# A change to a kernel

A Trainium2 kernel in Tile for eight cores. Each change is traced through the code before it is run; then its result is given, and at the end why.

## The inputs

From the reference program:

~~~python
D_MODEL = 2048
BATCH = 1
SEQ = 256
DEPTH = 2
N_MIXERS = 2
EPS = 1e-6
CONV_WIDTH = 4
SSD_EXPAND = 2
SSD_D_INNER = SSD_EXPAND * D_MODEL
SSD_HEAD_DIM = 64
SSD_HEADS = SSD_D_INNER // SSD_HEAD_DIM
SSD_GROUPS = 8
SSD_HEADS_PER_GROUP = SSD_HEADS // SSD_GROUPS
SSD_D_STATE = 128
SSD_CHUNK = 128
SSD_BC_WIDTH = SSD_GROUPS * SSD_D_STATE
SSD_CONV_DIM = SSD_D_INNER + 2 * SSD_BC_WIDTH
SSD_PROJ = SSD_D_INNER + SSD_CONV_DIM + SSD_HEADS
ML_D_INNER = 2 * D_MODEL
ML_HEADS = 8
ML_V_DIM = ML_D_INNER // ML_HEADS
ML_QK_DIM = ML_V_DIM // 2
ML_QK_WIDTH = 2 * ML_HEADS * ML_QK_DIM
ML_CHUNK = 64
ML_PROJ = ML_QK_WIDTH + 3 * ML_D_INNER + 2 * ML_HEADS
N_SSD = (DEPTH + 1) // 2
N_ML = DEPTH // 2
kernel_name = "hybrid_ssd_mlstm_adaln_trunk"
F32 = jnp.float32
~~~

The reference program's inputs, by name, type and shape, before any split over the cores:

~~~text
x: bfloat16 [1, 256, 2048]
c: bfloat16 [1, 2048]
norm_w: bfloat16 [2, 2048]
ada_w: bfloat16 [2, 2048, 6144]
ada_b: bfloat16 [2, 6144]
ssd_w_in: bfloat16 [1, 2048, 10304]
ssd_conv_w: bfloat16 [1, 4, 6144]
ssd_conv_b: bfloat16 [1, 6144]
ssd_dt_bias: bfloat16 [1, 64]
ssd_a_log: bfloat16 [1, 64]
ssd_d: bfloat16 [1, 64]
ssd_norm_w: bfloat16 [1, 4096]
ssd_w_out: bfloat16 [1, 4096, 2048]
ml_w_in: bfloat16 [1, 2048, 16400]
ml_conv_w: bfloat16 [1, 4, 4096]
ml_conv_b: bfloat16 [1, 4096]
ml_igate_b: bfloat16 [1, 8]
ml_fgate_b: bfloat16 [1, 8]
ml_norm_w: bfloat16 [1, 4096]
ml_w_out: bfloat16 [1, 4096, 2048]
final_norm_w: bfloat16 [2048]
~~~

## The kernel

This version passes the check below.

~~~python
from concourse import mybir
import concourse.bass as bass
BF = mybir.dt.bfloat16
F32 = mybir.dt.float32
AF = mybir.ActivationFunctionType
ALU = mybir.AluOpType
AX = mybir.AxisListType
ALL = ("core_a", "core_b", "hbm")
GROUPS = [list(range(8))]
EPS = 1e-6
def input_shard_spec():
    return {
        "ssd_w_out": (None, ALL, None),
        "ml_w_out": (None, ALL, None),
        "ssd_norm_w": (None, ALL),
        "ml_norm_w": (None, ALL),
        "ssd_dt_bias": (None, ALL),
        "ssd_a_log": (None, ALL),
        "ssd_d": (None, ALL),
        "ml_igate_b": (None, ALL),
        "ml_fgate_b": (None, ALL),
    }
def kernel(tc, ins, outs):
    nc = tc.nc
    pe, act, dve, pool, sp = nc.tensor, nc.scalar, nc.vector, nc.gpsimd, nc.sync
    ds = bass.ds
    pid = nc.sync.partition_id()
    apid = nc.scalar.partition_id()
    gpid = nc.gpsimd.partition_id()
    vpid = nc.vector.partition_id()
    import contextlib
    stack = contextlib.ExitStack()
    with stack:
        cst = stack.enter_context(tc.sbuf_pool(name="cst", bufs=1))
        wp = stack.enter_context(tc.sbuf_pool(name="wp", bufs=12))
        psA = stack.enter_context(tc.psum_pool(name="psA", bufs=3))
        psM = stack.enter_context(tc.psum_pool(name="psM", bufs=2))
        psY = stack.enter_context(tc.psum_pool(name="psY", bufs=1))
        psS = stack.enter_context(tc.psum_pool(name="psS", bufs=2))
        def acc_t():
            return psA.tile([128, 4, 128], F32, name="acc")
        def mm_t():
            return psM.tile([128, 512], F32, name="mm")
        def sm_t():
            return psS.tile([128, 512], F32, name="sm")
        def wchunk():
            return wp.tile([128, 16, 256], BF, name="wch")
        def t_(shape, dt, name, tag=None):
            return cst.tile(shape, dt, name=name, tag=tag or name)
        def tt(out, a, b, op):
            return dve.tensor_tensor(out=out, in0=a, in1=b, op=op)
        def sts(out, a, s, op0, b, op1):
            return dve.scalar_tensor_tensor(out=out, in0=a, scalar=s, in1=b, op0=op0, op1=op1)
        ET = mybir.EngineType
        stack.enter_context(tc.manual_schedule(engines={ET.PE, ET.Activation, ET.DVE, ET.SP}))
        identf = t_([128, 128], F32, "identf")
        dve.memset(identf[:], 1.0)
        pool.affine_select(out=identf[:], in_=identf[:], compare_op=ALU.is_equal, fill=0.0, base=0,
                           pattern=[[-1, 128]], channel_multiplier=1)
        onesb = t_([128, 128], BF, "onesb")
        dve.memset(onesb[:], 1.0)
        onesf = t_([128, 128], F32, "onesf")
        dve.memset(onesf[:], 1.0)
        zeror = t_([1, 128], F32, "zeror")
        dve.memset(zeror[:], 0.0)
        tri = t_([128, 256], F32, "tri")
        dve.memset(tri[:], 1.0)
        pool.affine_select(out=tri[:], in_=tri[:], compare_op=ALU.is_ge, fill=0.0, base=0,
                           pattern=[[1, 256]], channel_multiplier=-1)
        negm = t_([128, 128], BF, "negm")
        dve.memset(negm[:], 0.0)
        pool.affine_select(out=negm[:], in_=negm[:], compare_op=ALU.is_ge, fill=-1e30, base=0,
                           pattern=[[1, 128]], channel_multiplier=-1)
        i3 = t_([72, 8], BF, "i3")
        dve.memset(i3[:], 0.0)
        nhalf = t_([128, 1], F32, "nhalf")
        dve.memset(nhalf[:], -0.5)
        xpre = t_([128, 6, 259], BF, "xpre", "xpre")
        dve.memset(xpre[:, :, 0:3], 0.0)
        a3 = t_([72, 256], BF, "a3")
        dve.memset(a3[:], 0.0)
        rows2 = t_([64, 128], BF, "rows2")
        dve.memset(rows2[:], 0.0)
        rowsE = t_([16, 128], BF, "rowsE")
        dve.memset(rowsE[:], 0.0)
        aWb = t_([128, 16, 40], BF, "aWb", "xdt")
        dve.memset(aWb[:], 0.0)
        ones8 = t_([8, 256], F32, "ones8", "xa")
        dve.memset(ones8[:], 1.0)
        rows = t_([128, 128], BF, "rows")
        dve.memset(rows[:], 0.0)
        crow = t_([16, 128], BF, "crow")
        act.dma_start(out=crow[:], in_=ins["c"].rearrange("b (k f) -> (b k) f", f=128))
        ab = ins["ada_b"].rearrange("l (s c) -> l s c", s=3)
        def ada_bias(l):
            act.dma_start(out=rowsE[0:6, :],
                          in_=ab[l, :, ds(apid * 256, 256)].rearrange("s (j f) -> s j f", f=128))
        ada_bias(0)
        act.dma_start(out=rowsE[6:10, :], in_=ins["norm_w"][:, ds(apid * 256, 256)].rearrange("l (j f) -> l j f", f=128))
        brow = t_([1, 536], BF, "brow")
        act.dma_start(out=brow[0:1, 0:8], in_=ins["ssd_dt_bias"][0:1, :])
        act.dma_start(out=brow[0:1, 8:16], in_=ins["ssd_a_log"][0:1, :])
        act.dma_start(out=brow[0:1, 16:24], in_=ins["ssd_d"][0:1, :])
        xt = [t_([128, 2048], BF, "xt%d" % h, "hT%d" % h) for h in range(2)]
        xv = ins["x"][0].rearrange("(t p) d -> p t d", p=128)
        sp.dma_start(out=xt[0][:], in_=xv[:, 0, :])
        ada = [ins["ada_w"][l].rearrange("(k p) c -> p k c", p=128) for l in range(2)]
        def load_ada(l, s, parts=4):
            w = wchunk()
            n = 16 // parts
            for h in range(parts):
                last = sp.dma_start(out=w[:, n * h:n * h + n, :],
                                    in_=ada[l][:, n * h:n * h + n, ds(pid * 256 + s * 2048, 256)])
            return w
        w_sc0 = load_ada(0, 1)
        w_sh0 = load_ada(0, 0)
        sp.dma_start(out=xt[1][:], in_=xv[:, 1, :])
        pool.dma_start(out=rows[16:32, :], in_=ins["ssd_conv_w"][0, :, ds(gpid * 512, 512)].rearrange("k (j f) -> k j f", f=128))
        cwb = ins["ssd_conv_w"][0, :, 4096:6144].rearrange("k (b c) -> b k c", b=2)
        pool.dma_start(out=rows[32:40, :], in_=cwb[:, :, ds(gpid * 128, 128)])
        pool.dma_start(out=rows[40:42, :], in_=ins["ssd_conv_b"][0, 4096:6144].rearrange("(b c) -> b c", b=2)[:, ds(gpid * 128, 128)])
        pool.dma_start(out=brow[0:1, 24:536], in_=ins["ssd_conv_b"][0:1, ds(gpid * 512, 512)])
        pool.dma_start(out=rows[42:46, :], in_=ins["ssd_norm_w"].rearrange("l (j f) -> (l j) f", f=128))
        xo = t_([32, 2048], BF, "xo", "eBB")
        for h in range(2):
            pool.dma_start(out=xo[16 * h:16 * h + 16, :], in_=ins["x"][0, ds(gpid * 16 + 128 * h, 16), :])
        def dep(inst, on, sync, reason):
            nm = lambda x: getattr(x, "ins", x)
            tc.add_manual_dep(nm(inst), nm(on).name, mybir.DependencyInfo(
                mybir.DependencyClass.Sync if sync else mybir.DependencyClass.NoSync, mybir.DependencyReason.DATA), reason=reason)
        Wi = ins["ssd_w_in"][0].rearrange("(k p) c -> p k c", p=128)
        Wm = ins["ml_w_in"][0].rearrange("(k p) c -> p k c", p=128)
        w_dt = t_([128, 16, 8], BF, "w_dt")
        sp.dma_start(out=w_dt[:], in_=Wi[:, :, ds(pid * 8 + 10240, 8)])
        def load_cols(W, off, stride):
            w = wchunk()
            for h in range(4):
                lds.append(sp.dma_start(out=w[:, 4 * h:4 * h + 4, :], in_=W[:, 4 * h:4 * h + 4, ds(pid * stride + off, 256)]))
            return w
        lds = []
        w_x = [load_cols(Wi, 4096 + 256 * i, 512) for i in range(2)]
        ident = t_([128, 128], BF, "ident")
        dve.tensor_copy(ident[:], identf[:])
        tiny = t_([1, 2], F32, "tiny")
        def preload(f):
            act.activation(tiny[0:1, 0:1], nhalf[0:1, 0:1], f)
        cs = t_([16, 128], F32, "cs")
        act.activation(cs[:], crow[:], AF.Silu)
        ps = sm_t()
        pe.matmul(ps[:, 0:16], cs[:], identf[0:16, 0:16], start=True, stop=True)
        c2 = t_([128, 16, 2], BF, "c2")
        dve.tensor_copy(c2[:, :, 0], ps[:, 0:16])
        tt(c2[:, :, 1], ps[:, 0:16], c2[:, :, 0], ALU.subtract)
        def gemv(ps, off, w):
            for j in range(2):
                for k in range(16):
                    o = 2 * (off + j)
                    pe.matmul(ps[:, o:o + 2], w[:, k, j * 128:(j + 1) * 128], c2[:, k, :], start=(k == 0), stop=(k == 15))
        def exchange(dst, src, stream, **kw):
            with tc.collective(replica_groups=GROUPS, shared_outs=[dst], sems=1, stream=stream) as cc:
                inc = cc.remote_dma_broadcast_einops(dst, src, remote_sem=cc.sems[0], **kw)
                cc.wait_inc(cc.sems[0], inc, acquire=[dst])
                return cc.last_trigger
        def fold2(out, ps, n, bias):
            v = ps[:, 0:2 * n].rearrange("p (c two) -> p c two", two=2)
            tt(out, v[:, :, 0], bias, ALU.add)
            tt(out, out, v[:, :, 1], ALU.add)
        powx = []
        ssx = t_([128, 2], F32, "ssx")
        rx = t_([128, 2], F32, "rx")
        xTr = t_([128, 16, 256], BF, "xTr", "s2")
        xnT = [[t_([128, 8, 128], F32, "xnT%d%d" % (h, i), "n%d%d" % (h, i)) for i in range(2)] for h in range(2)]
        rbs = [t_([128, 128], F32, "rb%d" % h) for h in range(2)]
        def colscale(out, col, n=128):
            dg = t_([128, 128], F32, "dg")
            dve.tensor_scalar(out=dg[0:n, 0:n], in0=identf[0:n, 0:n], scalar1=col, scalar2=None, op0=ALU.mult)
            pe.matmul(out, onesf[0:n, :], dg[0:n, 0:n], start=True, stop=True)
        def x_square(h):
            junk = t_([128, 2048], BF, "junk", ("eAA", "eAB")[h])
            act.activation(junk[:], xt[h][:], AF.Square, accum_out=ssx[:, h:h + 1])
        def x_rstd(h):
            dve.tensor_scalar(out=ssx[:, h:h + 1], in0=ssx[:, h:h + 1], scalar1=1.0 / 2048, scalar2=EPS, op0=ALU.mult, op1=ALU.add)
            powx.append(pool.tensor_tensor(out=rx[:, h:h + 1], in0=ssx[:, h:h + 1], in1=nhalf[:], op=ALU.pow))
        def x_bcast(h):
            ps = sm_t()
            colscale(ps[:, 0:128], rx[:, h:h + 1])
            dve.tensor_copy(rbs[h][:], ps[:, 0:128])
        def x_tr(h, kk, eng):
            ps = mm_t()
            for k2 in range(4):
                k = 4 * kk + k2
                pe.matmul(ps[:, 128 * k2:128 * k2 + 128], xt[h][:, k * 128:k * 128 + 128], ident[:], start=True, stop=True)
            v = ps[:].rearrange("p (a b) -> p a b", a=4)
            o = xTr[:, 4 * kk:4 * kk + 4, 128 * h:128 * h + 128]
            if eng is act:
                act.copy(o, v)
            else:
                dve.tensor_copy(o, v)
        def x_norm(h, kks=range(4)):
            for kk in kks:
                tt(xnT[h][kk // 2][:, 4 * (kk % 2):4 * (kk % 2) + 4, :], xTr[:, 4 * kk:4 * kk + 4, 128 * h:128 * h + 128],
                   rbs[h][:].unsqueeze(1).to_broadcast([128, 4, 128]), ALU.mult)
        x_square(0)
        x_tr(0, 0, dve)
        x_tr(0, 1, dve)
        x_rstd(0)
        x_tr(0, 2, act)
        x_tr(0, 3, act)
        m0 = t_([128, 4], F32, "m0")
        M0 = t_([128, 8, 4], F32, "M0")
        ps = sm_t()
        pe.matmul(ps[:, 0:16], rowsE[:], ident[0:16, 0:16], start=True, stop=True)
        prm = t_([128, 16], F32, "prm")
        dve.tensor_copy(prm[:], ps[:, 0:16])
        psm = sm_t()
        gemv(psm, 2, w_sc0)
        x_bcast(0)
        gemv(psm, 0, w_sh0)
        x_norm(0, [0, 1])
        fold2(m0[:], psm, 4, prm[:, 0:4])
        sts(m0[:, 2:4], m0[:, 2:4], 1.0, ALU.add, prm[:, 6:8], ALU.mult)
        trig0 = exchange(M0[:], m0[:], "m0", repeat="R p f -> S p R f")
        for p_ in powx:
            dep(trig0, p_, False, "token norms before the exchange")
        dep(lds[2], trig0, True, "loads behind the modulation exchange")
        x_square(1)
        x_rstd(1)
        x_norm(0, [2, 3])
        for b in range(3):
            dve.tensor_copy(i3[32 * b:32 * b + 8, :], ident[32 * b:32 * b + 8, 32 * b:32 * b + 8])
        sel8 = t_([8, 8, 16], BF, "sel8")
        dve.tensor_copy(sel8[:], ident[0:8, 0:8].unsqueeze(2).to_broadcast([8, 8, 16]))
        for kk in range(2):
            x_tr(1, kk, act)
        prsT = t_([128, 32], F32, "prs")
        prs = prsT[:]
        hb = t_([128, 8], F32, "hb")
        hcol = t_([8, 2], F32, "hcol")
        dgx = t_([128, 4, 4, 128], BF, "dgx", "dg_c")
        def prs_make():
            ps = sm_t()
            pe.matmul(ps[:, 0:32], rows[0:64, :], ident[0:64, 16:48], start=True, stop=True)
            pe.matmul(ps[:, 32:40], onesb[0:1, :], brow[0:1, 16:24], start=True, stop=True)
            for i in range(2):
                pe.matmul(ps[0:8, 40 + i:41 + i], brow[0:1, 8 * i:8 * i + 8], onesb[0:1, 0:1], start=True, stop=True)
            dve.tensor_copy(prsT[:], ps[:, 0:32])
            dve.tensor_copy(hb[:], ps[:, 32:40])
            dve.tensor_copy(hcol[:], ps[0:8, 40:42])
        def dg_build(js, eng):
            return [eng.tensor_scalar(out=dgx[:, j, k, :], in0=ident[:], scalar1=prs[:, 4 * k + j:4 * k + j + 1], scalar2=None, op0=ALU.mult)
                    for j in js for k in range(4)]
        prs_make()
        warm = psY.tile([128, 4, 128], F32, name="yps")
        def warm_up(n):
            for _ in range(n):
                pe.matmul(warm[:], ident[:], negm[:].unsqueeze(1).to_broadcast([128, 4, 128]), start=True, stop=True)
        warm_up(4)
        w_bc = wchunk()
        Wbc = Wi[:, :, 8192:10240].rearrange("p k (b c) -> p k b c", b=2)
        for hf in range(2):
            for b in range(2):
                sp.dma_start(out=w_bc[:, 8 * hf:8 * hf + 8, 128 * b:128 * b + 128], in_=Wbc[:, 8 * hf:8 * hf + 8, b, ds(pid * 128, 128)])
        w_z = [load_cols(Wi, 256 * i, 512) for i in range(2)]
        def load_wout(name):
            Wo = ins[name][0].rearrange("(k p) d -> p k d", p=128)
            res = []
            for i in range(2):
                w = wp.tile([128, 4, 1024], BF, name="wch")
                for h in range(4):
                    sp.dma_start(out=w[:, h, :], in_=Wo[:, h, 1024 * i:1024 * i + 1024])
                res.append(w)
            return res
        sp.dma_start(out=rows2[0:6, :], in_=ab[1, :, ds(pid * 256, 256)].rearrange("s (j f) -> s j f", f=128))
        for qk in range(2):
            sp.dma_start(out=rows2[6 + 8 * qk:14 + 8 * qk, :],
                           in_=ins["ml_conv_w"][0, :, ds(pid * 256 + 2048 * qk, 256)].rearrange("k (j f) -> k j f", f=128))
        mcb = ins["ml_conv_b"][0].rearrange("(q c) -> q c", q=2)
        sp.dma_start(out=rows2[22:26, :], in_=mcb[:, ds(pid * 256, 256)].rearrange("q (j f) -> q j f", f=128))
        sp.dma_start(out=rows2[26:30, :], in_=ins["ml_norm_w"].rearrange("l (j f) -> (l j) f", f=128))
        gbr = t_([1, 2], BF, "gbr")
        sp.dma_start(out=gbr[0:1, 0:1], in_=ins["ml_igate_b"][0:1, :])
        sp.dma_start(out=gbr[0:1, 1:2], in_=ins["ml_fgate_b"][0:1, :])
        w_o1 = load_wout("ssd_w_out")
        w_a1 = [load_ada(0, 2)] + [load_ada(1, s) for s in range(2)]
        iq = len(lds)
        w_q = load_cols(Wm, 0, 256)
        w_k = load_cols(Wm, 2048, 256)
        wgr = t_([128, 16, 16], BF, "wgr")
        sp.dma_start(out=wgr[:], in_=Wm[:, :, 16384:16400])
        w_v = [load_cols(Wm, 4096 + 256 * i, 512) for i in range(2)]
        w_og = [load_cols(Wm, 8192 + 256 * i, 512) for i in range(2)]
        w_mz = [load_cols(Wm, 12288 + 256 * i, 512) for i in range(2)]
        w_o2 = load_wout("ml_w_out")
        w_g1 = load_ada(1, 2)
        fnr = t_([8, 256], BF, "fnr")
        sp.dma_start(out=fnr[:], in_=ins["final_norm_w"].rearrange("(b f) -> b f", f=256))
        Acol = t_([8, 1], F32, "Acol")
        DI = t_([128, 8, 128], BF, "DI")
        def di_make():
            for h in range(8):
                dve.tensor_scalar(out=DI[:, h, :], in0=ident[:], scalar1=hb[:, h:h + 1], scalar2=None, op0=ALU.mult)
        xres = t_([128, 16, 32], BF, "xres")
        hT = [t_([128, 16, 128], BF, "hT_%d" % h, "hT%d" % h) for h in range(2)]
        def make_h(h, engs):
            for k in range(16):
                eng = engs[k % len(engs)]
                r, j = k // 2, k % 2
                o = hT[h][:, k, :]
                if eng is act:
                    act.activation(o, xnT[h][k // 8][:, k % 8, :], AF.Identity, scale=M0[:, r, 2 + j:3 + j], bias=M0[:, r, j:j + 1])
                else:
                    x_ = eng.tensor_scalar(out=o, in0=xnT[h][k // 8][:, k % 8, :], scalar1=M0[:, r, 2 + j:3 + j],
                                           scalar2=M0[:, r, j:j + 1], op0=ALU.mult, op1=ALU.add)
                    if eng is pool:
                        last = x_
            return last
        aW = t_([128, 16, 8], F32, "aW", "sqo")
        sh2 = t_([128, 16, 2], BF, "sh2")
        tt(aW[:].rearrange("p (r j) c -> p r j c", j=2), w_dt[:].rearrange("p (r j) c -> p r j c", j=2),
           M0[:, :, 2:4].unsqueeze(3).to_broadcast([128, 8, 2, 8]), ALU.mult)
        HE = [dve, act, dve, act, dve, dve, act, dve, pool, act, dve, pool, dve, act, dve, pool]
        ph = make_h(0, HE)
        for i_ in dg_build([0, 1, 2, 3], pool):
            dep(i_, ph, False, "h first")
        dve.tensor_copy(aWb[:, :, 0:8], aW[:])
        tt(aWb[:, :, 32:40], aW[:], aWb[:, :, 0:8], ALU.subtract)
        dve.tensor_copy(sh2[:, :, 0].rearrange("p (r j) -> p r j", j=2), M0[:, :, 0:2])
        tt(sh2[:, :, 1].rearrange("p (r j) -> p r j", j=2), M0[:, :, 0:2], sh2[:, :, 0].rearrange("p (r j) -> p r j", j=2), ALU.subtract)
        preload(AF.Softplus)
        def dt_mm():
            psd = sm_t()
            psc = sm_t()
            for k in range(16):
                pe.matmul(psd[0:40, 0:256], aWb[:, k, :], xTr[:, k, :], start=(k == 0), stop=(k == 15))
            for k in range(16):
                pe.matmul(psc[0:8, 0:2], w_dt[:, k, :], sh2[:, k, :], start=(k == 0), stop=(k == 15))
            return psd, psc
        dtc = t_([8, 1], F32, "dtc")
        dlo = t_([8, 256], F32, "dlo", "rsum")
        dtr = t_([8, 256], F32, "dtr", "cvb")
        avr = t_([8, 256], F32, "avr", "x1_0")
        acs = t_([8, 256], F32, "acs", "x1_1")
        dts = t_([128, 2, 8], F32, "dts")
        amid = t_([8, 256], BF, "amid")
        ares = t_([8, 2, 256], F32, "ares", "cvq")
        na3 = t_([72, 256], BF, "na3", "xb")
        def proj(w, h_of):
            ps = acc_t()
            for j in range(2):
                for k in range(16):
                    pe.matmul(ps[:, j, :], w[:, k, 128 * j:128 * j + 128], h_of(k), start=(k == 0), stop=(k == 15))
            return ps[:, 0:2, :]
        def h1(h):
            return lambda k: hT[h][:, k, :]
        bc = t_([128, 2, 256], BF, "bc")
        xs = t_([128, 2, 512], BF, "xs")
        xdt = t_([128, 2, 512], BF, "xdt")
        gTs = [t_([128, 4, 128], BF, "gT%d" % h) for h in range(2)]
        fbs = [t_([128, 128], F32, "fb%d" % h) for h in range(2)]
        Md = {}
        Ed = {}
        BLK = {"AA": (0, 0), "AB": (0, 1), "BB": (1, 1)}
        def dt_rest(psd, psc):
            act.copy(dlo[:], psd[32:40, 0:256])
            tt(dtc[:], psc[0:8, 0:1], hcol[:, 0:1], ALU.add)
            tt(dtc[:], psc[0:8, 1:2], dtc[:], ALU.add)
            tt(dlo[:], psd[0:8, 0:256], dlo[:], ALU.add)
            for t in range(2):
                tt(dlo[:, 128 * t:128 * t + 128], dlo[:, 128 * t:128 * t + 128], rbs[t][0:8, :], ALU.mult)
            act.activation(dtr[:], dlo[:], AF.Softplus, bias=dtc[:])
            act.activation(Acol[:], hcol[:, 1:2], AF.Exp)
        def av_make():
            dve.tensor_scalar(out=avr[:], in0=dtr[:], scalar1=Acol[:], scalar2=-1.0, op0=ALU.mult, op1=ALU.mult)
            dve.tensor_tensor_scan(out=acs[:], data0=ones8[:], data1=avr[:], initial=0.0, op0=ALU.mult, op1=ALU.add)
            dve.tensor_copy(a3[0:8, :], acs[:])
            tt(ares[:, 0, :], acs[:], a3[0:8, :], ALU.subtract)
            dve.tensor_copy(amid[:], ares[:, 0, :])
            dve.tensor_copy(a3[32:40, :], ares[:, 0, :])
            tt(ares[:, 1, :], ares[:, 0, :], amid[:], ALU.subtract)
            dve.tensor_copy(a3[64:72, :], ares[:, 1, :])
            dve.tensor_scalar(out=na3[:], in0=a3[:], scalar1=-1.0, scalar2=None, op0=ALU.mult)
        def dts_make():
            ps = sm_t()
            for t in range(2):
                pe.matmul(ps[:, 8 * t:8 * t + 8], dtr[:, 128 * t:128 * t + 128], identf[0:8, 0:8], start=True, stop=True)
            dve.tensor_copy(dts[:], ps[:, 0:16].rearrange("p (t h) -> p t h", t=2))
        def e_blk(nm):
            sb, tb = BLK[nm]
            E_ = t_([128, 8, 128], F32, "E" + nm, "e" + nm)
            for q in range(2):
                ps = mm_t()
                v = ps[:].rearrange("p (a b) -> p a b", a=4)
                pe.matmul(v, na3[:, 128 * sb:128 * sb + 128], i3[:, 4 * q:4 * q + 4].unsqueeze(2).to_broadcast([72, 4, 128]),
                          start=True, stop=False, skip_group_check=True)
                for i in range(4):
                    h = 4 * q + i
                    pe.matmul(v[:, i, :], i3[:, h:h + 1].to_broadcast([72, 128]), a3[:, 128 * tb:128 * tb + 128],
                              start=False, stop=(i == 3 and sb != tb), skip_group_check=True)
                if sb == tb:
                    pe.matmul(v, ident[:], negm[:].unsqueeze(1).to_broadcast([128, 4, 128]),
                              start=False, stop=True, skip_group_check=True)
                act.activation(E_[:, 4 * q:4 * q + 4, :], v, AF.Exp)
            Ed[nm] = E_
        def xres_make():
            ps = mm_t()
            for k in range(16):
                pe.matmul(ps[:, 32 * k:32 * k + 32], xo[:, 128 * k:128 * k + 128], ident[0:32, 0:32], start=True, stop=True)
            act.copy(xres[:].rearrange("p a b -> p (a b)"), ps[:])
        def rms_col(pcol, extra=None):
            col = t_([128, 1], F32, "rcol")
            if extra is None:
                dve.tensor_scalar(out=col[:], in0=pcol, scalar1=1.0 / 512, scalar2=EPS, op0=ALU.mult, op1=ALU.add)
            else:
                sts(col[:], pcol, 1.0 / 512, ALU.mult, extra, ALU.add)
            pool.tensor_tensor(out=col[:], in0=col[:], in1=nhalf[:], op=ALU.pow)
            return col
        def conv(out, src, t0, w, b):
            dve.tensor_scalar(out=out[0], in0=src[0][:, t0:t0 + 128], scalar1=w[0][0], scalar2=b[0], op0=ALU.mult, op1=ALU.add)
            dve.tensor_scalar(out=out[1], in0=src[1][:, t0:t0 + 128], scalar1=w[1][0], scalar2=b[1], op0=ALU.mult, op1=ALU.add)
            for k in range(1, 4):
                for i in range(2):
                    sts(out[i], src[i][:, t0 + k:t0 + k + 128], w[i][k], ALU.mult, out[i], ALU.add)
        def s_x(i, h):
            ps = proj(w_x[i], h1(h))
            act.copy(xpre[:, 2 * i:2 * i + 2, 3 + 128 * h:131 + 128 * h], ps)
        def s_xconv(h):
            t0 = 128 * h
            pc = mm_t()
            pe.matmul(pc[:], onesb[0:1, :], brow[0:1, 24:536], start=True, stop=False, skip_group_check=True)
            for j in range(4):
                for k in range(4):
                    pe.matmul(pc[:, 128 * j:128 * j + 128], xpre[:, j, t0 + k:t0 + k + 128], dgx[:, j, k, :],
                              start=False, stop=(j == 3 and k == 3), skip_group_check=True)
            act.activation(xs[:, h, :], pc[:], AF.Silu)
        def s_xdt(h):
            tt(xdt[:, h, :].rearrange("p (h c) -> p h c", h=8), xs[:, h, :].rearrange("p (h c) -> p h c", h=8),
               dts[:, h, :].unsqueeze(2).to_broadcast([128, 8, 64]), ALU.mult)
        def s_bc(h):
            t0 = 128 * h
            ps = proj(w_bc, h1(h))
            act.copy(xpre[:, 4:6, 3 + t0:131 + t0], ps)
        def s_bcconv(h):
            t0 = 128 * h
            cv = t_([128, 2, 128], F32, "cvb")
            conv([cv[:, b, :] for b in range(2)], [xpre[:, 4 + b] for b in range(2)], t0,
                 [[prs[:, 16 + 4 * b + k:17 + 4 * b + k] for k in range(4)] for b in range(2)], [prs[:, 24 + b:25 + b] for b in range(2)])
            act.activation(bc[:, :, t0:t0 + 128], cv[:], AF.Silu)
        def s_cb(h):
            t0 = 128 * h
            for nm in (["AA"] if h == 0 else ["AB", "BB"]):
                sb = BLK[nm][0]
                pc = mm_t()
                pe.matmul(pc[:, 0:128], bc[:, 0, 128 * sb:128 * sb + 128], bc[:, 1, t0:t0 + 128], start=True, stop=True)
                cb = t_([128, 128], F32, "cb" + nm)
                dve.tensor_copy(cb[:], pc[:, 0:128])
                M = t_([128, 8, 128], BF, "M" + nm)
                for q in range(2):
                    tt(M[:, 4 * q:4 * q + 4, :], Ed[nm][:, 4 * q:4 * q + 4, :], cb[:].unsqueeze(1).to_broadcast([128, 4, 128]), ALU.mult)
                Md[nm] = M
        st = {}
        def s_y(h):
            yps = psY.tile([128, 4, 128], F32, name="yps")
            st["y"] = yps
            for j in range(4):
                for hh in range(2):
                    hd = 2 * j + hh
                    o = yps[64 * hh:64 * hh + 64, j, :]
                    c = slice(64 * hd, 64 * hd + 64)
                    pe.matmul(o, xs[:, h, c], DI[:, hd, :], start=True, stop=False, skip_group_check=True)
                    if h == 0:
                        pe.matmul(o, xdt[:, 0, c], Md["AA"][:, hd, :], start=False, stop=True, skip_group_check=True)
                    else:
                        pe.matmul(o, xdt[:, 0, c], Md["AB"][:, hd, :], start=False, stop=False, skip_group_check=True)
                        pe.matmul(o, xdt[:, 1, c], Md["BB"][:, hd, :], start=False, stop=True, skip_group_check=True)
        def s_z(i, h):
            st["z%d%d" % (i, h)] = proj(w_z[i], h1(h))
        def s_gate(i, h):
            if i == 0:
                st["sz"] = t_([128, 4, 128], F32, "sz")
                st["sq"] = t_([128, 4, 128], BF, "sq")
                st["pss"] = sm_t()
            sz, sq, pss, yps = st["sz"], st["sq"], st["pss"], st["y"]
            s = slice(2 * i, 2 * i + 2)
            act.activation(sz[:, s, :], st["z%d%d" % (i, h)], AF.Silu)
            tt(sz[:, s, :], yps[:, s, :], sz[:, s, :], ALU.mult)
            act.activation(sq[:, s, :], sz[:, s, :], AF.Square)
            tt(gTs[h][:, s, :], sz[:, s, :], prs[:, 26 + 2 * i:28 + 2 * i].unsqueeze(2).to_broadcast([128, 2, 128]), ALU.mult)
        def s_ss(i):
            for j in range(2 * i, 2 * i + 2):
                pe.matmul(st["pss"][:, 0:1], st["sq"][:, j, :], onesb[:, 0:1], start=(j == 0), stop=(j == 3))
        def fscale(fb, extra=None):
            col = rms_col(st["pss"][:, 0:1], extra)
            dg = t_([128, 128], F32, "dg")
            dve.tensor_scalar(out=dg[:], in0=identf[:], scalar1=col[:], scalar2=None, op0=ALU.mult)
            return dg
        def fbcast(fb, dg):
            pb = sm_t()
            pe.matmul(pb[:, 0:128], onesf[:], dg[:], start=True, stop=True)
            dve.tensor_copy(fb[:], pb[:, 0:128])
        obfs = {}
        def o_mm(w_o, y, kk):
            ps = acc_t()
            for k2 in range(4):
                k = 4 * kk + k2
                w = w_o[k // 8]
                c = (k % 8) * 128
                for j in range(4):
                    pe.matmul(ps[:, k2, :], w[:, j, c:c + 128], y[:, j, :], start=(j == 0), stop=(j == 3))
            return ps
        def o_ev(ps, fb, kk):
            if kk == 0:
                st["obf"] = t_([128, 8, 16, 16], BF, "obf", "n00")
            tt(st["obf"][:, :, 4 * kk:4 * kk + 4, :].rearrange("p s k t -> p k s t"),
               ps[:].rearrange("p k (s t) -> p k s t", s=8),
               fb[:].rearrange("p (s t) -> p s t", s=8).unsqueeze(1).to_broadcast([128, 4, 8, 16]), ALU.mult)
        def o_send(tag):
            rcv = t_([128, 8, 256], BF, "rcv", "n01")
            exchange(rcv[:], st["obf"][:].rearrange("p s k t -> p s (k t)"), tag, rearrange="R p S f -> S p R f")
            return rcv
        def o_sum(rcv, tag, on_pe):
            if not on_pe:
                sm = t_([128, 256], F32, "psum_" + tag, "rsum")
                dve.tensor_reduce(out=sm[:], in_=rcv[:].rearrange("p r f -> p f r"), axis=AX.X, op=ALU.add)
                return sm[:]
            ps = mm_t()
            for r in range(8):
                pe.matmul(ps[:, 0:256], ident[:], rcv[:, r, :], start=(r == 0), stop=(r == 7))
            return ps[:, 0:256]
        mg = t_([128, 2], F32, "mg")
        MG = t_([128, 8, 2], F32, "MG")
        m1 = t_([128, 4], F32, "m1")
        M1 = t_([128, 8, 4], F32, "M1")
        m2 = t_([128, 2], F32, "m2")
        M2 = t_([128, 8, 2], F32, "M2")
        x1 = [t_([128, 16, 16], F32, "x1_%d" % h) for h in range(2)]
        hT2 = t_([128, 2, 8, 256], BF, "hT2", "s1")
        hT2n = t_([128, 16, 256], BF, "hT2n", "s2")
        def v4(ap):
            return ap.rearrange("p (r j) t -> p r j t", r=8)
        def v3(ap):
            return ap.rearrange("p a b -> p (a b)")
        def mf(M):
            return M.unsqueeze(3).to_broadcast([128, 8, 2, 16])
        def prm2_make():
            ps = sm_t()
            pe.matmul(ps[:, 0:32], rows2[:], ident[0:64, 0:32], start=True, stop=True)
            p2 = t_([128, 32], F32, "prm2")
            dve.tensor_copy(p2[:], ps[:, 0:32])
            return p2
        def mod_gate0():
            ps = sm_t()
            gemv(ps, 0, w_a1[0])
            fold2(mg[:], ps, 2, prm[:, 4:6])
            exchange(MG[:], mg[:], "mg", repeat="R p f -> S p R f")
        def mod_1(i):
            if i == 0:
                st["pm"] = sm_t()
            gemv(st["pm"], 2 * i, w_a1[1 + i])
            if i == 1:
                fold2(m1[:], st["pm"], 4, prm2[:, 0:4])
                sts(m1[:, 2:4], m1[:, 2:4], 1.0, ALU.add, prm[:, 8:10], ALU.mult)
                tr = exchange(M1[:], m1[:], "m1", repeat="R p f -> S p R f")
                dep(lds[iq], tr, True, "loads behind the exchange")
        def b_x1(h, P1):
            X = x1[h]
            tt(v4(X[:]), P1.rearrange("p (r j t) -> p r j t", r=8, j=2), mf(MG[:]), ALU.mult)
            tt(X[:], X[:], xres[:, :, 16 * h:16 * h + 16], ALU.add)
            sqo = t_([128, 16, 16], BF, "sqo")
            act.activation(sqo[:], X[:], AF.Square)
            st["sqo"] = sqo
        def b_ss():
            pss = sm_t()
            for k in range(16):
                pe.matmul(pss[0:16, 0:1], st["sqo"][:, k, :], onesb[:, 0:1], start=(k == 0), stop=(k == 15))
            col = t_([16, 1], F32, "col16")
            dve.tensor_scalar(out=col[:], in0=pss[0:16, 0:1], scalar1=1.0 / 2048, scalar2=EPS, op0=ALU.mult, op1=ALU.add)
            pool.tensor_tensor(out=col[:], in0=col[:], in1=nhalf[0:16, :], op=ALU.pow)
            st["col"] = col
        def b_h2(h):
            xa = t_([128, 16, 16], F32, "xa")
            pb = sm_t()
            colscale(pb[:, 0:16], st["col"][:], 16)
            tt(xa[:], x1[h][:], pb[:, 0:16].unsqueeze(1).to_broadcast([128, 16, 16]), ALU.mult)
            hown = t_([128, 16, 16], BF, "hown")
            tt(v4(xa[:]), v4(xa[:]), mf(M1[:, :, 2:4]), ALU.mult)
            tt(v4(hown[:]), v4(xa[:]), mf(M1[:, :, 0:2]), ALU.add)
            tr = exchange(hT2[:, h], v3(hown[:]), "h2%d" % h, repeat="R p f -> S p R f")
            if h == 0:
                dep(lds[iq + 4], tr, True, "loads behind the exchange")
            for k in range(0, 16, 2):
                pool.tensor_copy(hT2n[:, k:k + 2, 128 * h:128 * h + 128].rearrange("p k (r t) -> p k r t", r=8),
                                 hT2[:, h, :, 16 * k:16 * k + 32].rearrange("p r (k t) -> p k r t", k=2))
        s_x(0, 0)
        for kk in range(2, 4):
            x_tr(1, kk, act)
        x_bcast(1)
        psd, psc = dt_mm()
        x_norm(1)
        dt_rest(psd, psc)
        s_x(1, 0)
        xres_make()
        make_h(1, HE)
        av_make()
        s_x(0, 1)
        e_blk("AA")
        s_bc(0)
        dts_make()
        e_blk("AB")
        e_blk("BB")
        s_x(1, 1)
        preload(AF.Silu)
        s_bcconv(0)
        di_make()
        s_xconv(0)
        s_xdt(0)
        s_z(0, 0)
        s_cb(0)
        s_z(1, 0)
        s_y(0)
        s_gate(0, 0)
        s_gate(1, 0)
        s_bc(1)
        s_ss(0)
        s_ss(1)
        dg = fscale(fbs[0])
        s_bcconv(1)
        s_xconv(1)
        s_xdt(1)
        p0 = o_mm(w_o1, gTs[0], 0)
        fbcast(fbs[0], dg)
        for kk in range(4):
            o_ev(p0, fbs[0], kk)
            if kk < 3:
                p0 = o_mm(w_o1, gTs[0], kk + 1)
        rcvA = o_send("x1a")
        s_cb(1)
        prm2 = prm2_make()
        mod_gate0()
        s_z(0, 1)
        mod_1(0)
        s_y(1)
        s_gate(0, 1)
        s_z(1, 1)
        s_ss(0)
        s_gate(1, 1)
        mod_1(1)
        s_ss(1)
        dg = fscale(fbs[1])
        P1A = o_sum(rcvA, "x1a", False)
        b_x1(0, P1A)
        p0 = o_mm(w_o1, gTs[1], 0)
        fbcast(fbs[1], dg)
        o_ev(p0, fbs[1], 0)
        p0 = o_mm(w_o1, gTs[1], 1)
        b_ss()
        o_ev(p0, fbs[1], 1)
        p0 = o_mm(w_o1, gTs[1], 2)
        b_h2(0)
        o_ev(p0, fbs[1], 2)
        p0 = o_mm(w_o1, gTs[1], 3)
        o_ev(p0, fbs[1], 3)
        rcvB = o_send("x1b")
        wg = t_([128, 16, 2], BF, "wg")
        for i in range(2):
            dve.tensor_copy(wg[:, :, i:i + 1], wgr[:, :, ds(vpid + 8 * i, 1)])
        gb = t_([128, 2], F32, "gb")
        ps = sm_t()
        pe.matmul(ps[:, 0:2], onesb[0:1, :], gbr[0:1, :], start=True, stop=True)
        dve.tensor_copy(gb[:], ps[:, 0:2])
        dve.tensor_scalar(out=gb[:, 1:2], in0=gb[:, 1:2], scalar1=-1.0, scalar2=None, op0=ALU.mult)
        gcol = t_([128, 2, 2], F32, "gcol")
        uc = t_([128, 2], F32, "uc")
        MtA = t_([1, 2, 128], F32, "MtA")
        nMt = t_([1, 2, 128], F32, "nMt")
        nFM = t_([1, 2, 128], F32, "nFM")
        EE = {nm: t_([128, 128], F32, "EE" + nm) for nm in BLK}
        PP = {nm: t_([128, 128], BF, "PP" + nm) for nm in BLK}
        em = t_([128, 2], F32, "em")
        mx = t_([128, 2, 2], F32, "mx")
        qpre = t_([128, 4, 259], BF, "qpre", "xpre")
        dve.memset(qpre[:, :, 0:3], 0.0)
        qkT = t_([128, 4, 256], BF, "qkT", "MAA")
        vb = t_([128, 2, 512], BF, "vb", "MAB")
        yTs = [t_([128, 4, 128], BF, "yT%d" % h, "gT%d" % h) for h in range(2)]
        fb2 = [t_([128, 128], F32, "fbm%d" % h, "fb%d" % h) for h in range(2)]
        def h2(h):
            return lambda k: hT2[:, h, :, 16 * k:16 * k + 16]
        def nms(h):
            return ["AA"] if h == 0 else ["AB", "BB"]
        def m_qk(i, h):
            t0 = 128 * h
            ps = proj((w_q, w_k)[i], h2(h))
            act.copy(qpre[:, 2 * i:2 * i + 2, 3 + t0:131 + t0], ps)
        def m_gates(h):
            t0 = 128 * h
            pg = sm_t()
            for k in range(16):
                pe.matmul(pg[:, 0:2], hT2n[:, k, t0:t0 + 128], wg[:, k, :], start=(k == 0), stop=(k == 15))
            dve.tensor_scalar(out=gcol[:, h, 0:1], in0=pg[:, 0:1], scalar1=gb[:, 0:1], scalar2=None, op0=ALU.add)
            act.activation(gcol[:, h, 1:2], pg[:, 1:2], AF.Softplus, scale=-1.0, bias=gb[:, 1:2])
        def m_scan(h):
            pr = sm_t()
            pe.matmul(pr[0:1, 0:128], gcol[:, h, 1:2], tri[:, 0:128], start=True, stop=False)
            if h:
                pe.matmul(pr[0:1, 0:128], gcol[:, 0, 1:2], onesf[:], start=False, stop=False)
            pe.matmul(pr[0:1, 0:128], gcol[:, h, 0:1], identf[:], start=False, stop=True)
            pe.matmul(pr[0:1, 128:256], gcol[:, h, 1:2], tri[:, 0:128], start=True, stop=(h == 0))
            if h:
                pe.matmul(pr[0:1, 128:256], gcol[:, 0, 1:2], onesf[:], start=False, stop=True)
            pe.matmul(pr[:, 256:257], tri[:, 0:128], gcol[:, h, 1:2], start=True, stop=False)
            if h:
                pe.matmul(pr[:, 256:257], onesf[:], gcol[:, 0, 1:2], start=False, stop=False)
            pe.matmul(pr[:, 256:257], identf[:], gcol[:, h, 0:1], start=False, stop=True)
            dve.tensor_tensor_scan(out=MtA[:, h, :], data0=zeror[:], data1=pr[0:1, 0:128],
                                   initial=(0.0 if h == 0 else MtA[:, 0, 127:128]), op0=ALU.max, op1=ALU.max)
            dve.tensor_copy(uc[:, h:h + 1], pr[:, 256:257])
            dve.tensor_scalar(out=nMt[:, h, :], in0=MtA[:, h, :], scalar1=-1.0, scalar2=None, op0=ALU.mult)
            tt(nFM[:, h, :], pr[0:1, 128:256], MtA[:, h, :], ALU.subtract)
        def m_E(h):
            pE = sm_t()
            for i, nm in enumerate(nms(h)):
                diag = BLK[nm][0] == BLK[nm][1]
                o = pE[:, 128 * i:128 * i + 128]
                pe.matmul(o, onesf[0:1, :], nMt[:, h, :], start=True, stop=not diag, skip_group_check=True)
                if diag:
                    pe.matmul(o, ident[:], negm[:], start=False, stop=True, skip_group_check=True)
            pe.matmul(pE[:, 256:257], nFM[:, h, :], onesf[0:1, 0:1], start=True, stop=True)
            for i, nm in enumerate(nms(h)):
                act.activation(EE[nm][:], pE[:, 128 * i:128 * i + 128], AF.Exp, bias=uc[:, BLK[nm][0]:BLK[nm][0] + 1])
            act.activation(em[:, h:h + 1], pE[:, 256:257], AF.Exp)
        def m_conv(h, ii):
            t0 = 128 * h
            if ii[0] == 0:
                st["cv"] = t_([128, 4, 128], F32, "cvq")
            col = lambda i, k: prm2[:, 6 + 8 * (i // 2) + 2 * k + i % 2:7 + 8 * (i // 2) + 2 * k + i % 2]
            conv([st["cv"][:, i, :] for i in ii], [qpre[:, i] for i in ii], t0,
                 [[col(i, k) for k in range(4)] for i in ii], [prm2[:, 22 + i:23 + i] for i in ii])
        def m_silu(h):
            t0 = 128 * h
            act.activation(qkT[:, :, t0:t0 + 128], st["cv"][:], AF.Silu)
        def m_S(h):
            t0 = 128 * h
            pS = mm_t()
            for i, nm in enumerate(nms(h)):
                sb = BLK[nm][0]
                for j in range(2):
                    pe.matmul(pS[:, 128 * i:128 * i + 128], qkT[:, 2 + j, 128 * sb:128 * sb + 128], qkT[:, j, t0:t0 + 128],
                              start=(j == 0), stop=(j == 1))
            for i, nm in enumerate(nms(h)):
                sts(PP[nm][:], pS[:, 128 * i:128 * i + 128], 1.0 / 16, ALU.mult, EE[nm][:], ALU.mult)
        def m_v(i, h):
            t0 = 128 * h
            ps = acc_t()
            for k in range(16):
                pe.matmul(ps[:, 0:2, :].rearrange("p a b -> p (a b)"), hT2n[:, k, t0:t0 + 128], w_v[i][:, k, :], start=(k == 0), stop=(k == 15))
            act.mul(vb[:, h, 256 * i:256 * i + 256], ps[:, 0:2, :].rearrange("p a b -> p (a b)"), 0.5)
        def m_num(h):
            nm_ = nms(h)
            pd = sm_t()
            for i, nm in enumerate(nm_):
                pe.matmul(pd[:, 0:1], PP[nm][:], onesb[:, 0:1], start=(i == 0), stop=(i == len(nm_) - 1))
            nps = psY.tile([128, 4, 128], F32, name="yps")
            st["n"] = nps
            for j in range(4):
                c = slice(128 * j, 128 * j + 128)
                for i, nm in enumerate(nm_):
                    pe.matmul(nps[:, j, :], vb[:, BLK[nm][0], c], PP[nm][:], start=(i == 0), stop=(i == len(nm_) - 1))
            m = mx[:, h, :]
            dve.tensor_copy(m[:, 0:1], pd[:, 0:1])
            sts(m[:, 0:1], m[:, 0:1], -1.0, ALU.mult, m[:, 0:1], ALU.max)
            tt(m[:, 0:1], m[:, 0:1], em[:, h:h + 1], ALU.max)
            sts(m[:, 1:2], m[:, 0:1], EPS, ALU.mult, m[:, 0:1], ALU.mult)
        def m_om(i, h):
            st["o%d%d" % (i, h)] = proj(w_og[i], h2(h))
        def m_o(i, h):
            if i == 0:
                st["og"] = t_([128, 4, 128], F32, "og", "sz")
                st["gn%d" % h] = t_([128, 4, 128], F32, "gn%d" % h, ("MBB", "eAB")[h])
                st["sq"] = t_([128, 4, 128], BF, "sq")
                st["pss"] = sm_t()
            og, gn, sq = st["og"], st["gn%d" % h], st["sq"]
            s = slice(2 * i, 2 * i + 2)
            act.activation(og[:, s, :], st["o%d%d" % (i, h)], AF.Tanh, scale=0.5)
            sts(v3(og[:, s, :]), v3(og[:, s, :]), 1.0, ALU.add, v3(st["n"][:, s, :]), ALU.mult)
            act.activation(sq[:, s, :], og[:, s, :], AF.Square)
            tt(gn[:, s, :], og[:, s, :], prm2[:, 26 + 2 * i:28 + 2 * i].unsqueeze(2).to_broadcast([128, 2, 128]), ALU.mult)
        def m_z(i, h):
            if i == 0:
                st["szm"] = t_([128, 4, 128], F32, "szm", "eAA")
            s = slice(2 * i, 2 * i + 2)
            ps = proj(w_mz[i], h2(h))
            act.activation(st["szm"][:, s, :], ps, AF.Silu)
            tt(yTs[h][:, s, :], st["gn%d" % h][:, s, :], st["szm"][:, s, :], ALU.mult)
        def mod_2():
            ps = sm_t()
            gemv(ps, 0, w_g1)
            fold2(m2[:], ps, 2, prm2[:, 4:6])
            exchange(M2[:], m2[:], "m2", repeat="R p f -> S p R f")
        fin = [t_([128, 8, 256], BF, "fin%d" % h, "n1%d" % h) for h in range(2)]
        ov = outs[0][0].rearrange("(h r t) (b d) -> h b t r d", h=2, t=16, b=8)
        fnw = t_([128, 256], BF, "fnw")
        def f_x2(h, P2):
            X = t_([128, 16, 16], F32, "x2", "eBB")
            tt(v4(X[:]), P2.rearrange("p (r j t) -> p r j t", r=8, j=2), mf(M2[:]), ALU.mult)
            tt(X[:], X[:], x1[h][:], ALU.add)
            sqf = t_([128, 16, 16], F32, "sqf")
            act.activation(sqf[:], X[:], AF.Square)
            xb = t_([128, 4, 2, 2, 16], BF, "xb")
            st["xb"] = xb
            for q in range(4):
                dve.tensor_copy(xb[:, q].rearrange("p f k t -> p k f t"), X[:, 4 * q:4 * q + 4, :].rearrange("p (k f) t -> p k f t", k=2))
            ss = t_([128, 16], F32, "ss")
            dve.tensor_reduce(out=ss[:], in_=sqf[:].rearrange("p k t -> p t k"), axis=AX.X, op=ALU.add)
            ss8 = t_([128, 8, 16], F32, "ss8")
            st["ss8"] = ss8
            dve.tensor_copy(ss8[:], ss[:].unsqueeze(1).to_broadcast([128, 8, 16]))
        def f_mm():
            xb = st["xb"]
            pf = mm_t()
            for q in range(4):
                for f in range(2):
                    pe.matmul(pf[32 * q:32 * q + 32, 128 * f:128 * f + 128], xb[:, q, f].rearrange("p k t -> p (k t)"), ident[:], start=True, stop=True)
            pss = sm_t()
            pe.matmul(pss[:, 0:1], st["ss8"][:].rearrange("p a b -> p (a b)"), onesf[:, 0:1], start=True, stop=True)
            r2 = t_([128, 1], F32, "r2")
            dve.tensor_scalar(out=r2[:], in0=pss[:, 0:1], scalar1=1.0 / 2048, scalar2=EPS, op0=ALU.mult, op1=ALU.add)
            pool.tensor_tensor(out=r2[:], in0=r2[:], in1=nhalf[:], op=ALU.pow)
            fo = t_([128, 256], BF, "fo")
            st["fo"] = fo
            sts(fo[:], pf[:, 0:256], r2[:], ALU.mult, fnw[:], ALU.mult)
        def f_send(h):
            exchange(fin[h][:], st["fo"][:], "fin%d" % h, repeat="R p f -> S p R f")
        def f_out(h):
            for b in range(8):
                (sp if b % 2 == 0 else act).dma_start(out=ov[h, b], in_=fin[h][16 * b:16 * b + 16, :, :])
        m_qk(0, 0)
        P1B = o_sum(rcvB, "x1b", False)
        b_x1(1, P1B)
        m_qk(1, 0)
        b_ss()
        m_conv(0, [0, 1])
        m_gates(0)
        m_v(0, 0)
        b_h2(1)
        m_conv(0, [2, 3])
        m_scan(0)
        m_v(1, 0)
        m_E(0)
        m_silu(0)
        m_S(0)
        m_om(0, 0)
        m_num(0)
        m_o(0, 0)
        m_om(1, 0)
        s_ss(0)
        m_o(1, 0)
        m_qk(0, 1)
        s_ss(1)
        dgA = fscale(fb2[0], mx[:, 0, 1:2])
        m_qk(1, 1)
        fbcast(fb2[0], dgA)
        m_conv(1, [0, 1])
        m_gates(1)
        m_z(0, 0)
        m_conv(1, [2, 3])
        m_scan(1)
        m_v(0, 1)
        m_E(1)
        m_silu(1)
        m_z(1, 0)
        m_v(1, 1)
        m_S(1)
        m_num(1)
        m_om(0, 1)
        m_o(0, 1)
        p0 = o_mm(w_o2, yTs[0], 0)
        for kk in range(4):
            o_ev(p0, fb2[0], kk)
            if kk < 3:
                p0 = o_mm(w_o2, yTs[0], kk + 1)
        rcvA = o_send("x2a")
        mod_2()
        m_om(1, 1)
        m_o(1, 1)
        s_ss(0)
        ps = sm_t()
        pe.matmul(ps[:, 0:256], sel8[:].rearrange("p a b -> p (a b)"), fnr[:], start=True, stop=True)
        dve.tensor_copy(fnw[:], ps[:, 0:256])
        m_z(0, 1)
        s_ss(1)
        dgB = fscale(fb2[1], mx[:, 1, 1:2])
        m_z(1, 1)
        fbcast(fb2[1], dgB)
        P2 = o_sum(rcvA, "x2a", False)
        f_x2(0, P2)
        p0 = o_mm(w_o2, yTs[1], 0)
        o_ev(p0, fb2[1], 0)
        f_mm()
        f_send(0)
        for kk in range(1, 4):
            p0 = o_mm(w_o2, yTs[1], kk)
            o_ev(p0, fb2[1], kk)
        rcvB = o_send("x2b")
        f_out(0)
        P2 = o_sum(rcvB, "x2b", True)
        f_x2(1, P2)
        f_mm()
        f_send(1)
        f_out(1)
~~~

## The check

Each version is built for the chip and then run in the instruction-level simulator with its race detector on. The run must end, and the outputs must be finite and agree with the reference within bounds. A version can fail by a data race, a semaphore race, a deadlock, NaN or inf, wrong values, a read of memory that it has not written, or a refusal by the build. The simulator fills memory that was never written with NaN and refuses most reads of bytes that still belong to an earlier tile. Tile gives a tile its slot at its first write; tiles of one tag take their slots in the order in which the code first writes them, while other ready work may be reordered; a deadlock over slots is found when the kernel is built.

## Change 1, to the kernel above

~~~diff
--- before.py
+++ after.py
@@ -181,9 +181,12 @@
         def x_rstd(h):
             dve.tensor_scalar(out=ssx[:, h:h + 1], in0=ssx[:, h:h + 1], scalar1=1.0 / 2048, scalar2=EPS, op0=ALU.mult, op1=ALU.add)
             powx.append(pool.tensor_tensor(out=rx[:, h:h + 1], in0=ssx[:, h:h + 1], in1=nhalf[:], op=ALU.pow))
-        def x_bcast(h):
+        def x_bc_mm(h):
             ps = sm_t()
             colscale(ps[:, 0:128], rx[:, h:h + 1])
+            return ps
+        def x_bcast(h):
+            ps = x_bc_mm(h)
             dve.tensor_copy(rbs[h][:], ps[:, 0:128])
         def x_tr(h, kk, eng):
             ps = mm_t()
@@ -226,11 +229,7 @@
         x_square(1)
         x_rstd(1)
         x_norm(0, [2, 3])
-        for b in range(3):
-            dve.tensor_copy(i3[32 * b:32 * b + 8, :], ident[32 * b:32 * b + 8, 32 * b:32 * b + 8])
-        sel8 = t_([8, 8, 16], BF, "sel8")
-        dve.tensor_copy(sel8[:], ident[0:8, 0:8].unsqueeze(2).to_broadcast([8, 8, 16]))
-        for kk in range(2):
+        for kk in range(4):
             x_tr(1, kk, act)
         prsT = t_([128, 32], F32, "prs")
         prs = prsT[:]
@@ -249,12 +248,12 @@
         def dg_build(js, eng):
             return [eng.tensor_scalar(out=dgx[:, j, k, :], in0=ident[:], scalar1=prs[:, 4 * k + j:4 * k + j + 1], scalar2=None, op0=ALU.mult)
                     for j in js for k in range(4)]
-        prs_make()
+        rb_ps = x_bc_mm(1)
         warm = psY.tile([128, 4, 128], F32, name="yps")
         def warm_up(n):
             for _ in range(n):
                 pe.matmul(warm[:], ident[:], negm[:].unsqueeze(1).to_broadcast([128, 4, 128]), start=True, stop=True)
-        warm_up(4)
+        warm_up(2)
         w_bc = wchunk()
         Wbc = Wi[:, :, 8192:10240].rearrange("p k (b c) -> p k b c", b=2)
         for hf in range(2):
@@ -320,8 +319,7 @@
            M0[:, :, 2:4].unsqueeze(3).to_broadcast([128, 8, 2, 8]), ALU.mult)
         HE = [dve, act, dve, act, dve, dve, act, dve, pool, act, dve, pool, dve, act, dve, pool]
         ph = make_h(0, HE)
-        for i_ in dg_build([0, 1, 2, 3], pool):
-            dep(i_, ph, False, "h first")
+        dve.tensor_copy(rbs[1][:], rb_ps[:, 0:128])
         dve.tensor_copy(aWb[:, :, 0:8], aW[:])
         tt(aWb[:, :, 32:40], aW[:], aWb[:, :, 0:8], ALU.subtract)
         dve.tensor_copy(sh2[:, :, 0].rearrange("p (r j) -> p r j", j=2), M0[:, :, 0:2])
@@ -591,57 +589,61 @@
                 pool.tensor_copy(hT2n[:, k:k + 2, 128 * h:128 * h + 128].rearrange("p k (r t) -> p k r t", r=8),
                                  hT2[:, h, :, 16 * k:16 * k + 32].rearrange("p r (k t) -> p k r t", k=2))
         s_x(0, 0)
-        for kk in range(2, 4):
-            x_tr(1, kk, act)
-        x_bcast(1)
+        prs_make()
+        for i_ in dg_build([0, 1, 2, 3], pool):
+            dep(i_, ph, False, "h first")
         psd, psc = dt_mm()
         x_norm(1)
         dt_rest(psd, psc)
+        make_h(1, HE)
         s_x(1, 0)
         xres_make()
-        make_h(1, HE)
         av_make()
+        for b in range(3):
+            dve.tensor_copy(i3[32 * b:32 * b + 8, :], ident[32 * b:32 * b + 8, 32 * b:32 * b + 8])
+        sel8 = t_([8, 8, 16], BF, "sel8")
+        dve.tensor_copy(sel8[:], ident[0:8, 0:8].unsqueeze(2).to_broadcast([8, 8, 16]))
         s_x(0, 1)
         e_blk("AA")
+        s_x(1, 1)
+        e_blk("AB")
         s_bc(0)
-        dts_make()
-        e_blk("AB")
         e_blk("BB")
-        s_x(1, 1)
         preload(AF.Silu)
         s_bcconv(0)
-        di_make()
+        dts_make()
         s_xconv(0)
         s_xdt(0)
+        di_make()
+        s_bc(1)
+        s_xconv(1)
+        s_bcconv(1)
         s_z(0, 0)
         s_cb(0)
+        s_xdt(1)
         s_z(1, 0)
         s_y(0)
         s_gate(0, 0)
         s_gate(1, 0)
-        s_bc(1)
         s_ss(0)
+        s_cb(1)
         s_ss(1)
         dg = fscale(fbs[0])
-        s_bcconv(1)
-        s_xconv(1)
-        s_xdt(1)
+        s_z(0, 1)
+        fbcast(fbs[0], dg)
         p0 = o_mm(w_o1, gTs[0], 0)
-        fbcast(fbs[0], dg)
         for kk in range(4):
             o_ev(p0, fbs[0], kk)
             if kk < 3:
                 p0 = o_mm(w_o1, gTs[0], kk + 1)
         rcvA = o_send("x1a")
-        s_cb(1)
-        prm2 = prm2_make()
-        mod_gate0()
-        s_z(0, 1)
-        mod_1(0)
         s_y(1)
         s_gate(0, 1)
         s_z(1, 1)
         s_ss(0)
+        prm2 = prm2_make()
+        mod_gate0()
+        mod_1(0)
         s_gate(1, 1)
         mod_1(1)
         s_ss(1)
~~~

### Trace

1. Hunks in order.
- `x_bcast` splits into `x_bc_mm` (one `sm` bank, tag `dg`) plus the copy to `rbs`.
- The `i3`/`sel8` copies leave; `x_tr(1, kk, act)` runs for kk 0..3 (tag `mm`).
- `prs_make()` gives way to `rb_ps = x_bc_mm(1)`; warm-up drops to 2.
- The `dg_build` loop leaves; the `rbs[1]` copy from `rb_ps` enters after `make_h(0, HE)`.
- The main sequence is reordered: `prs_make`, `dg_build`, `make_h(1)`, `i3`, `dts_make`, `di_make`, `s_bc(1)`, both convolutions of h=1, `s_cb(1)`, `s_z(0, 1)`, `prm2_make`, `mod_gate0`, `mod_1(0)`.

2. First reads against writers. `rbs[1]` is copied on DVE before `x_norm(1)` and `dt_rest`. `hcol` comes from `prs_make`, now after `s_x(0, 0)`, before `dt_rest`; `hb` precedes `di_make`. `prs` precedes `dg_build`, `s_bcconv` and `s_gate`. `i3` is zeroed at the start and filled after `av_make`, before `e_blk("AA")`. `sel8` is read only near the end. `prm2` is made before `mod_1(1)` reads `prm2[:, 0:4]`. `dts` precedes `s_xdt(0)`; `xs` and `bc` of h=1 precede `s_xdt(1)` and `s_cb(1)`. All names are bound in time.

3. The early `rb_ps`: `colscale` reads `rx[:, 1]`, written by the pool `pow` of `x_rstd(1)`. Could that block the modulation exchange? `m0` and `trig0` are already issued before `x_square(1)`, and `powx` then holds only the h=0 entry, so `trig0` does not wait for this `pow`. No cycle.

4. `sm` slots (2) in the opening: c2 transpose, prm, `psm`, `x_bcast(0)`, `rb_ps`, then `prs`, `psd`, `psc`. `rb_ps` is freed by the DVE copy after `make_h(0)`. PE reaches `prs` with the `psm` slot free, `psd` after the `rb_ps` copy, and `psc` after the three prs copies. On DVE those copies all precede `x_norm(1)`, so each slot is released without needing later PE work.

5. `hT1` is shared by `xt[1]` and `hT[1]`. The last reads of `xt[1]` are `x_tr(1, 2..3)`, now earlier; `make_h(1)` writes after them. `dt_mm` reads all of `xTr`, which is complete. On ACT, `dt_rest` comes before `make_h(1)`, and on DVE `x_norm(1)` precedes both, so neither queue waits on the other in a ring.

6. Tag `cvb` holds `dtr` and then `cv`. `dts_make` reads `dtr` on PE, and now stands after `s_bcconv(0)`, which first writes `cv`. Can DVE's `conv` block the read it waits for? The slot passes on once every accessor of `dtr` is done, the PE matmuls of `dts_make` included. PE's preceding work is `s_bc(0)` and `e_blk("BB")`; their `acc` and `mm` banks are drained by ACT copies and Exps placed ahead of the ACT Silu of `s_bcconv(0)`. The `sm` slot needed by `dts_make` is free, since `psd` and `psc` ended in `dt_rest`. So PE runs the two transposes, `dtr` is released, DVE runs `conv`, then copies `dts`. The order is unusual but acyclic per engine; the wait also keeps the bytes from being overwritten early.

7. Other shared tags: `aWb` (`xdt`) ends at `dt_mm`; `xo` (`eBB`) ends at `xres_make`, before `e_blk("BB")`; `avr`, `acs`, `ares` end in `av_make`. `xpre` columns for h=1 are written by `s_x(·, 1)` and `s_bc(1)` before the convolutions. The second `cv` waits for the first Silu, already ahead on ACT. Nothing else reverses.

8. `acc` (3 slots): z(0,0) and z(1,0) are held to their gates, then z(0,1) is held from before `o_mm` until `s_gate(0, 1)`. `o_mm(kk + 1)` needs a second bank while `o_ev(kk)` drains: 1 + 2 = 3. `s_z(1, 1)` finds a drained bank.

9. `sm` late: `pss` of h=1 is first written at `s_ss(0)` and held to `fscale`. Beside it go prm2, the `mod_gate0` bank and `pm`, one after another; `pm` stays until `mod_1(1)`. Between those, `s_gate(1, 1)` takes no bank. `fbcast` comes after `pm` has been folded. Two slots suffice.

10. `yps` is one slot: `s_y(1)` follows `s_gate(1, 0)`. The exchanges still go x1a, mg, m1 on every core, and loads behind `m1` concern only `w_q` onward; nothing before `m1` needs them.

11. Weighing: the riskiest access is `dtr` read after `cv` is named; the PE transposes in `dts_make`, which need nothing from `conv`, close it. No fault was found, so a pass is forecast, with a slot deadlock as the remaining risk.

Verdict before the run: it passes the check (chance of passing: 73 in 100).

### Result

The version passed the check.

## Why change 1 passed

A near version read memory that it had not written, or went out of bounds:

~~~text
concourse.bass_interp.WorkerFailure: Worker process crashed during simulation: 1 (exit code 1), 2 (exit code 1), 5 (exit code 1), 6 (exit code 1), 7 (exit code 1), 8 (exit code 1)
Worker 1 raised RuntimeError: Attempt to read data for sbuf tensor hcol_364 (id: 52) accessed memory that's uninitialized
(The other workers' errors are in this exception's `raised`, and on stderr.)
~~~

From that version to this one:

~~~diff
--- before.py
+++ after.py
@@ -590,18 +590,18 @@
                                  hT2[:, h, :, 16 * k:16 * k + 32].rearrange("p r (k t) -> p k r t", k=2))
         s_x(0, 0)
+        prs_make()
+        for i_ in dg_build([0, 1, 2, 3], pool):
+            dep(i_, ph, False, "h first")
         psd, psc = dt_mm()
         x_norm(1)
         dt_rest(psd, psc)
         make_h(1, HE)
-        prs_make()
-        for i_ in dg_build([0, 1, 2, 3], pool):
-            dep(i_, ph, False, "h first")
+        s_x(1, 0)
+        xres_make()
+        av_make()
         for b in range(3):
             dve.tensor_copy(i3[32 * b:32 * b + 8, :], ident[32 * b:32 * b + 8, 32 * b:32 * b + 8])
         sel8 = t_([8, 8, 16], BF, "sel8")
         dve.tensor_copy(sel8[:], ident[0:8, 0:8].unsqueeze(2).to_broadcast([8, 8, 16]))
-        s_x(1, 0)
-        xres_make()
-        av_make()
         s_x(0, 1)
         e_blk("AA")
~~~

It holds because `prs_make()` now stands before `dt_rest(psd, psc)`. That helper is the only writer of `hcol`, through `dve.tensor_copy(hcol[:], ps[0:8, 40:42])`. `dt_rest` reads it twice: `tt(dtc[:], psc[0:8, 0:1], hcol[:, 0:1], ALU.add)` on DVE and `act.activation(Acol[:], hcol[:, 1:2], AF.Exp)` on ACT.

Change 1 removes the early `prs_make()` that followed `dg_build`, so its new place decides. It follows `s_x(0, 0)`, ahead of `dt_mm()`. The writing copy therefore precedes both reads in the code, and the dependency recorded from write to read orders them across engines.

In the near version `prs_make()` came after `make_h(1, HE)`, hence after `dt_rest`. Nothing had written `hcol` when it was read, and an order kept by the tool cannot supply a write that comes later in the code. The message, "accessed memory that's uninitialized" on `hcol_364`, fits that order. It names the tensor but not the reader; the DVE add is the likely one, being first in the code, though the ACT read has the same fault.

The rule, a write to every byte before its first read, comes from the check and the message.

On a chip. No chip run of this version is shown, and a pass in the simulator leaves that open.

The trace in hindsight. Step 2 decided it: "`hcol` comes from `prs_make`, now after `s_x(0, 0)`, before `dt_rest`" names the writer, the place and the reader.

Step 9 holds in "Between those, `s_gate(1, 1)` takes no bank": `sm_t()` stands under `if i == 0`. The point matters, because `pss` and `pm` fill both `sm` slots there. Recounted, step 8's 1 + 2 = 3 `acc` banks and step 10's single `yps` slot agree with `bufs=3` and `bufs=1`.

The pass settles, for the build, the doubts on `cvb` in step 6 and on `sm` slots in steps 4 and 9.

To carry over. When a helper that fills several small tiles is moved, list every tile it writes and find each one's first reader in code order; here, as the `dg_build` loop that reads `prs` moved along with the helper, `hcol` had to be written before `dt_rest`.
